# A change to a kernel

A Trainium2 kernel in Tile. Each change is traced through the code before it is run; then its result is given, and at the end why.

## The inputs

From the reference program:

~~~python
D_MODEL = 2048
BATCH = 1
SEQ = 1024
DEPTH = 2
HEAD_DIM = 128
WIDTH_A = D_MODEL // 2
WIDTH_B = D_MODEL // 2
N_HEADS_A = WIDTH_A // HEAD_DIM
N_HEADS_B = WIDTH_B // HEAD_DIM
CHUNK = 128
Q_BLOCK = 128
SSM_WIDTH = D_MODEL // 2
SSM_GROUP = 16
SSM_GROUPS = SSM_WIDTH // SSM_GROUP
SSM_STATE = 64
EPS = 1e-6
DT_MIN = 1e-3
DT_MAX = 1e-1
kernel_name = "hybrid_sgu_stickbreak_s5_adaln"
_drawn_inputs = setup_inputs
def setup_inputs(seed: int = 0) -> dict:
    key = jax.random.key(seed)
    ks = jax.random.split(key, 24)
    n_even = (DEPTH + 1) // 2
    n_odd = DEPTH // 2
    d = D_MODEL
    nrm = jax.random.normal
    w_in_ab_cols = 3 * WIDTH_A + 4 * WIDTH_B
    log_dt = jax.random.uniform(ks[20], (n_odd, SSM_GROUPS), minval=math.log(DT_MIN), maxval=math.log(DT_MAX))
    n_idx = jnp.arange(SSM_STATE, dtype=jnp.float32)
    return {
        "x": nrm(ks[0], (BATCH, SEQ, d)),
        "c": nrm(ks[1], (BATCH, d)),
        "ln_pre_g": 1.0 + 0.02 * nrm(ks[2], (DEPTH, d)),
        "ln_post_g": 1.0 + 0.02 * nrm(ks[3], (DEPTH, d)),
        "w_mod": nrm(ks[4], (DEPTH, d, 3 * d)) * d ** -0.5,
        "b_mod": 0.02 * nrm(ks[5], (DEPTH, 3 * d)),
        "w_in_ab": nrm(ks[6], (n_even, d, w_in_ab_cols)) * d ** -0.5,
        "w_out_ab": nrm(ks[7], (n_even, WIDTH_A + WIDTH_B, d)) * (WIDTH_A + WIDTH_B) ** -0.5,
        "sgu_norm_g": 1.0 + 0.02 * nrm(ks[8], (n_even, WIDTH_A)),
        "sgu_w": nrm(ks[9], (n_even, N_HEADS_A, CHUNK, CHUNK)) * CHUNK ** -0.5,
        "sgu_b": 1.0 + 0.02 * nrm(ks[10], (n_even, N_HEADS_A, CHUNK)),
        "w_in_ssm": nrm(ks[11], (n_odd, d, 2 * SSM_WIDTH)) * d ** -0.5,
        "w_out_ssm": nrm(ks[12], (n_odd, SSM_WIDTH, d)) * SSM_WIDTH ** -0.5,
        "lam_re": -0.5 + 0.01 * nrm(ks[13], (n_odd, SSM_GROUPS, SSM_STATE)),
        "lam_im": math.pi * n_idx + 0.01 * nrm(ks[14], (n_odd, SSM_GROUPS, SSM_STATE)),
        "b_re": nrm(ks[15], (n_odd, SSM_GROUPS, SSM_STATE, SSM_GROUP)) * (2 * SSM_GROUP) ** -0.5,
        "b_im": nrm(ks[16], (n_odd, SSM_GROUPS, SSM_STATE, SSM_GROUP)) * (2 * SSM_GROUP) ** -0.5,
        "c_re": nrm(ks[17], (n_odd, SSM_GROUPS, SSM_GROUP, SSM_STATE)) * (2 * SSM_STATE) ** -0.5,
        "c_im": nrm(ks[18], (n_odd, SSM_GROUPS, SSM_GROUP, SSM_STATE)) * (2 * SSM_STATE) ** -0.5,
        "d_skip": nrm(ks[19], (n_odd, SSM_WIDTH)),
        "log_dt": log_dt,
        "w_glu": nrm(ks[21], (n_odd, SSM_WIDTH, SSM_WIDTH)) * SSM_WIDTH ** -0.5,
        "b_glu": 0.02 * nrm(ks[22], (n_odd, SSM_WIDTH)),
    }
def setup_inputs(seed=0):
    import zlib
    import numpy as np
    out = dict(_drawn_inputs(seed))
    spreads = {}
    factors = {'ln_pre_g': 2.723,
     'ln_post_g': 3.915,
     'sgu_norm_g': 144.712,
     'sgu_b': 86.394,
     'lam_re': 200.0,
     'b_glu': 8.0,
     'lam_im': 16.772,
     'b_re': 30.496,
     'b_im': 27.74,
     'c_re': 28.632,
     'c_im': 30.802,
     'log_dt': 21.604}
    for name, (base, spread) in spreads.items():
        noise = np.random.default_rng([zlib.crc32(name.encode()), seed]).standard_normal(out[name].shape)
        drawn = base * np.exp(spread * noise) if base else spread * noise
        out[name] = __import__('jax').numpy.asarray(drawn.astype(out[name].dtype))
    for name, factor in factors.items():
        out[name] = (out[name] * factor).astype(out[name].dtype)
    return out
~~~

## The kernel

This version passes the check below. Parts that the changes do not touch are left out, as marked.

~~~python
import math
from contextlib import ExitStack, nullcontext
import concourse.bass as bass
import concourse.tile as tile
from concourse import mybir
from concourse._compat import with_exitstack
from concourse.masks import make_identity
F32 = mybir.dt.float32
F32R = mybir.dt.float32r
BF16 = mybir.dt.bfloat16
AF = mybir.ActivationFunctionType
ALU = mybir.AluOpType
PSUM = bass.MemoryType.PSUM
DRAM = bass.MemoryType.DRAM
D = 2048
L = 1024
KT = 16
HD = 128
EPS = 1e-6
PE = mybir.EngineType.PE
class TableOrder:
    def __init__(self, nc, tc):
        self.nc, self.tc = nc, tc
        self.group = None
        self.last = []
        self.first = None
    def begin(self, group):
        if group == self.group:
            return
        self.group = group
        self.prev = self.last[-8:]
        self.last = []
        self.first = None
        if group == "explog":
            with ExitStack() as st:
                for p in self.prev:
                    st.enter_context(self.tc.issue_after(p))
                r = self.nc.scalar.preload_act_table_set("natural_log_exp_and_others")
            self.first = r.ins
    def act(self, out, in_, func, **kw):
        with ExitStack() as st:
            if self.first is not None:
                st.enter_context(self.tc.issue_after(self.first))
            else:
                for p in self.prev:
                    st.enter_context(self.tc.issue_after(p))
            r = self.nc.scalar.activation(out, in_, func, **kw)
        if self.first is None:
            self.first = r.ins
        self.last.append(r.ins)
        return r
@with_exitstack
def hybrid_trunk(ctx: ExitStack, tc: tile.TileContext, x, c, ln_pre_g, ln_post_g, w_mod, b_mod,
                 w_in_ab, w_out_ab, sgu_norm_g, sgu_w, sgu_b, w_in_ssm, w_out_ssm,
                 lam_re, lam_im, b_re, b_im, c_re, c_im, d_skip, log_dt, w_glu, b_glu, out):
    nc = tc.nc
    V, S, G, T = nc.vector, nc.scalar, nc.gpsimd, nc.tensor
    dma = nc.sync.dma_start
    tab = TableOrder(nc, tc)
    def hi_prio(n=4000):
        return tc.high_priority(offset=min(n, tc.cur_priority))
    def pool(name, bufs=1, **kw):
        return tc.tile_pool(name=name, bufs=bufs, reuse_waits="tile", **kw)
    const = ctx.enter_context(tc.tile_pool(name="const", bufs=1))
    dram = ctx.enter_context(tc.tile_pool(name="dram", bufs=1, space=DRAM))
    wp = ctx.enter_context(tc.tile_pool(name="wp", bufs=3))
# ... lines 67 to 69 left out
    ps_t = ctx.enter_context(tc.tile_pool(name="ps_t", bufs=1, space=PSUM))
    ps_o = ctx.enter_context(tc.tile_pool(name="ps_o", bufs=1, space=PSUM))
# ... lines 72 to 75 left out
    cat_d = dram.tile([16, 128, L], F32, name="cat_d")
    x1_d = dram.tile([8, 128, D], F32, name="x1_d")
    gg_d = dram.tile([3, D], F32, name="gg_d")
    u_d = dram.tile([8, 128, 1024], F32, name="u_d")
    z_d = dram.tile([8, 128, L], F32, name="z_d")
    g_d = dram.tile([8, 128, L], F32, name="g_d")
    wb_d = dram.tile([8, 128, 2048], F32, name="wb_d")
    wc_d = dram.tile([8, 128, 8, 128], F32, name="wc_d")
    kk_d = dram.tile([64, 16, 256], F32, name="kk_d")
    et_d = dram.tile([8, 128, 8, 256], F32, name="et_d")
    ident = const.tile([128, 128], F32, name="ident")
    make_identity(nc, ident)
    ones = const.tile([128, 1], F32, name="ones")
    V.memset(ones, 1.0)
    cols = const.tile([128, 128], F32, name="cols")
    cond = const.tile([128, KT], F32, name="cond")
    asc = const.tile([128, 2, KT], F32, name="asc")
# ... lines 93 to 118 stand in the diff
    SGUG = cols[:, 112:120]
    BGLU = cols[:, 120:128]
    def rstd_from(ss, n, cnt, pool, name):
        r = pool.tile([128, n], F32, tag=name, name=name)
        v = pool.tile([128, n], F32, tag=name + "v", name=name + "v")
        t = pool.tile([128, n], F32, tag=name + "t", name=name + "t")
        V.tensor_scalar(out=v, in0=ss, scalar1=1.0 / cnt, scalar2=EPS, op0=ALU.mult, op1=ALU.add)
        tab.act(r, v, AF.Ln)
        tab.act(r, r, AF.Exp, scale=-0.5)
        V.tensor_tensor(out=t, in0=r, in1=r, op=ALU.mult)
        V.tensor_tensor(out=t, in0=t, in1=v, op=ALU.mult)
# ... lines 130 to 139 stand in the diff
            t = pool.tile([128, n], F32, tag="sct", name="sct")
            V.tensor_tensor(out=t, in0=ps_scale, in1=BSC[layer][:, ks], op=ALU.add)
            V.scalar_tensor_tensor(out=asc[:, layer, ks], in0=t, scalar=1.0, in1=GPRE[layer][:, ks],
                                   op0=ALU.add, op1=ALU.mult)
        if ps_shift is not None:
            V.tensor_tensor(out=shf[:, layer, ks], in0=ps_shift, in1=BSH[layer][:, ks], op=ALU.add)
    def matvec(acc, m, k):
        if k == 0:
            V.tensor_scalar(out=acc, in0=m, scalar1=cond[:, k:k + 1], scalar2=None, op0=ALU.mult)
        else:
            V.scalar_tensor_tensor(out=acc, in0=m, scalar=cond[:, k:k + 1], in1=acc, op0=ALU.mult, op1=ALU.add)
    RAW, SUB = 1024, 512
    def split(h, lo, r, eng=V):
        S.activation(h, r, AF.Copy)
        eng.tensor_tensor(out=lo, in0=r, in1=h, op=ALU.subtract)
    def load_raw(parts, ncols, dma=dma):
        raw = wp.tile([128, RAW], F32, tag="wraw", name="wraw")
        rv = raw.rearrange("p (k n) -> p k n", n=ncols)
        for k, c0, src in parts:
            dma(out=rv[:, k:k + src.shape[1], c0:c0 + src.shape[2]], in_=src)
        return raw
    st = {}
    def load_w(parts, ncols, eng=V, raw=None, dma_=dma):
        if raw is None:
            with hi_prio():
                raw = load_raw(parts, ncols, dma_)
        for i in range(RAW // SUB):
            with hi_prio():
                h = wp.tile([128, SUB], F32R, tag="whi", name="whi")
                lo = wp.tile([128, SUB], F32R, tag="wlo", name="wlo")
                split(h, lo, raw[:, i * SUB:(i + 1) * SUB], eng)
            yield h.rearrange("p (k n) -> p k n", n=ncols), lo.rearrange("p (k n) -> p k n", n=ncols)
    def mm3(ps, sh, sl, mh, ml, first, last):
        T.matmul(ps, sh, mh, start=first, stop=False)
        T.matmul(ps, sh, ml, start=False, stop=False)
        T.matmul(ps, sl, mh, start=False, stop=last)
    def gemm(nk, ncols, src, banks, evac, name, pre=None, eng=V):
        ps = [mm_tile(name) for _ in banks]
        kr, ks = RAW // ncols, SUB // ncols
        k0 = 0
        for ci in range(nk // kr):
            if pre is not None:
                pre(ci)
            for wh, wl in load_w(src(ci * kr, (ci + 1) * kr), ncols, eng):
                if k0 + ks < nk:
                    for kk in range(ks):
                        for b, (wd, f) in enumerate(banks):
                            mm3(ps[b][:, :wd], *f(k0 + kk, wh[:, kk], wl[:, kk]), k0 + kk == 0, False)
                else:
                    for b, (wd, f) in enumerate(banks):
                        for kk in range(ks):
                            mm3(ps[b][:, :wd], *f(k0 + kk, wh[:, kk], wl[:, kk]), k0 + kk == 0, kk == ks - 1)
                        with hi_prio():
                            evac(b, ps[b])
                k0 += ks
# ... lines 195 to 197 left out
    def src_ab(s0, s1, h):
        def src(k0, k1):
            if s1 is None:
                return [(0, 0, w7[:, k0:k1, s0, h * 128:(h + 2) * 128])]
            return [(0, i * 128, w7[:, k0:k1, s, h * 128:(h + 1) * 128]) for i, s in enumerate((s0, s1))]
        return src
    def opT(k, wh, wl, cb, hf):
        cs = slice(cb * 128, (cb + 1) * 128)
        return wh[:, cs], wl[:, cs], hTh[hf][:, k, :], hTl[hf][:, k, :]
    def banks_T(halves):
        return [(512, lambda k, wh, wl, cb=cb, hf=hf: opT(k, wh, wl, cb, hf)) for cb in range(2) for hf in halves]
    def banks_N(hf):
        res = []
        for t in range(4):
            def f(k, wh, wl, t=t):
                s = slice(t * 128, (t + 1) * 128)
                return hTh[hf][:, k, s], hTl[hf][:, k, s], wh, wl
            res.append((256, f))
        return res
    first = ((6, None), (3, 4), (0, 2))
    pq_stack = ctx.enter_context(ExitStack())
    pq = pq_stack.enter_context(pool("pq"))
    pu = pq_stack.enter_context(pool("pu"))
    pv = pq_stack.enter_context(pool("pv"))
    wv0 = w_mod[0].rearrange("(k p) n -> p k n", p=128)
    def perm(t):
        return t.rearrange("p (j n) -> p n j", j=8)
    def new_bz():
        st["bz"] = [pq.tile([128, L], F32, tag=f"bz{i}", name=f"bz{i}") for i in range(2)]
    def new_qk():
        st["q"], st["k"] = (pq.tile([128, L], F32, tag=n, name=n) for n in "qk")
    def new_uz():
        st["u"], st["z"] = (pu.tile([128, L], F32, tag=n, name=n) for n in ("u", "zg"))
    def evac_bz(cb, hf, ps):
        S.activation(perm(st["bz"][cb])[:, hf * 64:(hf + 1) * 64, :], ps.rearrange("p (n j) -> p n j", j=8), AF.Copy)
    def evac_qk(cb, hf, ps):
        S.activation(st["qk"[cb]][:, hf * 512:(hf + 1) * 512], ps, AF.Copy,
                     scale=(1.0 / math.sqrt(HD) if cb == 0 else 1.0))
    def evac_uz(cb, hf, ps):
        S.activation(st["uz"[cb]][:, hf * 512:(hf + 1) * 512], ps, AF.Copy)
    def proj_T(h, s0, s1, ev, name, halves=((0, 1),), eng=V):
        for hs in halves:
            def evac(b, ps, hs=hs):
                cb, hf = divmod(b, len(hs))
                ev(cb, hs[hf], ps)
            gemm(KT, 256, src_ab(s0, s1, h), banks_T(hs), evac, f"{name}{h}e", None, eng)
    def new_v():
        st["av"] = pv.tile([128, 8, 128], F32, tag="av", name="av")
        st["v"] = pv.tile([128, 8, 128], F32, tag="v", name="v", bufs=2)
    def proj_v(h, hf):
        av, v = st["av"], st["v"]
        def evac(b, ps):
            S.activation(av[:, hf * 4 + b, :], ps[:, 0:128], AF.Copy)
# ... lines 251 to 263 stand in the diff
                S.activation(junk, xt[:, t, :], AF.Square, accum_out=ss[:, t:t + 1])
            r = rstd_from(ss, 4, D, p0, f"r{n}")
            for t in range(4):
                if t % 2:
# ... lines 268 to 274 stand in the diff
            for i in range(4):
                T.transpose(pz[:, i * 128:(i + 1) * 128], xt[:, i, cs], ident)
            sc, sh = asc[:, 0, k:k + 1], shf[:, 0, k:k + 1]
            hi = hTh[hf][:, k, :]
            S.activation(hi, pz, AF.Identity, scale=sc, bias=sh)
            full = xt[:, :, cs]
# ... lines 281 to 340 stand in the diff
                last = dma(out=xb[:, t, :], in_=x[0, (4 + t) * 128:(5 + t) * 128, :])
        x_norm(xb, rb[:, 0:2048], 1)
        hTh[1] = big_tile(1, [128, KT, 512], F32R, "hTh1")
        hTl[1] = big_tile(1, [128, KT, 512], F32R, "hTl1")
        new_v()
        proj_v(0, 0)
        xbank = [ps_z.tile([128, 512], F32, tag="z", name="xT") for _ in range(2)]
        with hi_prio():
            for k in range(KT):
                h_tile(1, k, xb, xbank[k % 3] if k % 3 < 2 else ps_t.tile([128, 512], F32, tag="t", name="xT"))
        proj_T(0, *first[0], evac_bz, "bz", ((1,),))
        proj_T(0, *first[1], evac_qk, "qk", ((1,),))
        proj_v(0, 1)
    with pool("pa") as pa, pool("pst") as pst, pool("pat", 2) as pat, ExitStack() as pm_stack:
        pm = pm_stack.enter_context(pool("pm"))
        rows2 = pm.tile([128, 512], F32, tag="mraw", name="rows2", bufs=4)[0:64, 0:128]
        for i in range(2):
            dma(out=rows2[16 * i:16 * i + 16], in_=flat_rows(b_mod[i, 4096:6144], 16))
        dma(out=rows2[32:64], in_=ln_post_g.rearrange("l (r p) -> (l r) p", p=128))
        ps2 = ps_t.tile([128, 64], F32, tag="t", name="cols_ps")
        T.transpose(ps2, rows2, ident[0:64, 0:64])
# ... lines 362 to 367 left out
        def mod_chunk(layer, n0):
            acc = pm.tile([128, 512], F32, tag="macc", name="macc")
            wv = w_mod[layer].rearrange("(k p) n -> p k n", p=128)
            for k in range(KT):
                m = pm.tile([128, 512], F32, tag="mraw", name="mraw", bufs=4)
                dma(out=m, in_=wv[:, k, n0:n0 + 512])
                matvec(acc, m, k)
            part, q = n0 // D, (n0 % D) // 512
            row = part == 2 or (layer == 1 and part == 1)
            if row:
                ps = ps_t.tile([128, 4], F32, tag="t", name="gate_ps")
                col_sums(ps, acc, 4)
                r = layer if part == 2 else 2
                g = gates[:, r * 16 + q * 4:r * 16 + q * 4 + 4]
                ks = slice(q * 4, (q + 1) * 4)
                V.tensor_tensor(out=g, in0=ps, in1=(GATEB if part == 2 else BSC)[layer][:, ks], op=ALU.add)
                V.scalar_tensor_tensor(out=g, in0=g, scalar=0.0 if part == 2 else 1.0,
                                       in1=(GPOST if part == 2 else GPRE)[layer][:, ks], op0=ALU.add, op1=ALU.mult)
            else:
                ps = ps_t.tile([128, 4], F32, tag="t", name="cs")
                col_sums(ps, acc, 4)
                scale_shift(layer, slice(q * 4, (q + 1) * 4), ps if part == 1 else None, ps if part == 0 else None, pm)
        def sgu_scale(h):
            av = st["av"]
            ss = pa.tile([128, 8], F32, tag="ssg", name="ssg")
            jk = pa.tile([128, 128], BF16, tag="sgj", name="sgj")
            for t in range(8):
                S.activation(jk, av[:, t, :], AF.Square, accum_out=ss[:, t:t + 1])
            r = rstd_from(ss, 8, HD, pa, "rsg")
            V.tensor_tensor(out=av, in0=av, in1=r.unsqueeze(2).to_broadcast([128, 8, 128]), op=ALU.mult)
        def sgu_mix(h):
            av = st["av"]
            with hi_prio():
                wr = pa.tile([128, 128], F32, tag="sw", name="sw")
                G.dma_start(out=wr, in_=sgu_w[0, h])
                G.affine_select(out=wr, in_=wr, pattern=[[-1, 128]], base=0, channel_multiplier=1,
                                compare_op=ALU.is_ge, fill=0.0)
                pw = ps_t.tile([128, 128], F32, tag="t", name="sgw")
                T.transpose(pw, wr, ident)
# ... lines 407 to 409 left out
                G.dma_start(out=bb, in_=sgu_b[0, h].partition_broadcast(128))
            s = pa.tile([128, L], F32, tag="sg", name="sg")
            st["s"] = s
            for hf in range(2):
                pz = ps_z.tile([128, 512], F32, tag="z", name="sg_ps")
                for i in range(4):
                    T.matmul(pz[:, i * 128:(i + 1) * 128], av[:, hf * 4 + i, :], wt, start=True, stop=True)
                V.scalar_tensor_tensor(out=s[:, hf * 512:(hf + 1) * 512].rearrange("p (a b) -> p a b", a=4),
                                       in0=pz.rearrange("p (a b) -> p a b", a=4), scalar=SGUG[:, h:h + 1],
                                       in1=bb.unsqueeze(1).to_broadcast([128, 4, 128]), op0=ALU.mult, op1=ALU.add)
        def sgu_out(h):
            u, z, s = st["u"], st["z"], st["s"]
# ... lines 422 to 424 left out
            dma(out=cat_d[h], in_=u)
        def attention(h):
            q, kT, v, bz = st["q"], st["k"], st["v"], st["bz"][h % 2]
            for i in range(8):
                nk = (i + 1) * 128
                units = [(512, nk), (0, 512)] if nk > 512 else [(0, nk)]
                oT = ps_o.tile([128, 128], F32, tag="o", name="oT")
                carry = 0.0
                nb_done = 0
                for (k0, k1) in units:
                    w = k1 - k0
                    diag = k1 == nk
                    z = ps_z.tile([128, 512], F32, tag="z", name="z")
                    T.matmul(z[:, :w], q[:, i * 128:(i + 1) * 128], kT[:, k0:k1], start=True, stop=True)
                    a = pat.tile([128, 512], F32, tag="sp", name="sp")
                    tab.act(a[:, :w], z[:, :w], AF.Abs)
                    tab.act(a[:, :w], a[:, :w], AF.Exp, scale=-1.0)
                    tab.act(a[:, :w], a[:, :w], AF.Ln, bias=1.0)
                    V.scalar_tensor_tensor(out=a[:, :w], in0=z[:, :w], scalar=0.0, in1=a[:, :w], op0=ALU.max, op1=ALU.add)
                    if diag:
                        G.affine_select(out=a[:, w - 128:w], in_=a[:, w - 128:w], pattern=[[-1, 128]], base=0,
                                        channel_multiplier=1, compare_op=ALU.is_gt, fill=0.0)
                    b = pat.tile([128, 512], F32, tag="wt", name="wt")
                    rev = slice(None, None, -1)
                    V.tensor_tensor_scan(out=b[:, :w][:, rev], data0=ones.to_broadcast([128, w]), data1=a[:, :w][:, rev],
# ... lines 450 to 542 left out
    with pool("pb") as pb:
        gg = pb.tile([128, D], F32, name="gg0")
        dma(out=gg, in_=gg_d[0].partition_broadcast(128))
        arow = pb.tile([128, D], F32, name="arow")
        dma(out=arow, in_=gg_d[2].partition_broadcast(128))
# ... lines 548 to 558 left out
        for hf in range(2):
# ... lines 560 to 582 left out
            s1 = pb.tile([128, 4, 4], F32, tag="s1", name="s1", bufs=2)
            for b in range(4):
# ... lines 585 to 599 left out
                rb = rstd_from(sb, 1, D, pb, "rb")
# ... lines 601 to 625 left out
    with pool("pc") as pc:
        def stage(ps, dst, tag="stg"):
# ... lines 628 to 640 left out
        def proj_z(cg, halves, pre=None):
# ... lines 642 to 648 left out
            def evac(b, ps):
                cb, hf = divmod(b, len(halves))
# ... lines 651 to 654 left out
        def s5_block(b):
# ... lines 656 to 660 left out
            for q in range(2):
                wb = pc.tile([128, 4, 2, 128], F32, tag="wb", name="wb", bufs=2)
                dma(out=wb.rearrange("p a b c -> p (a b c)"), in_=wb_d[b][:, q * 1024:(q + 1) * 1024])
                et = pc.tile([128, 4, 2, 128], F32, tag="et", name="et", bufs=2)
# ... lines 665 to 684 left out
            def mul(o, x_, y_):
                V.tensor_tensor(out=o, in0=x_, in1=y_, op=ALU.mult)
            for q in range(2):
                gs_ = slice(q * 4, (q + 1) * 4)
                wb, et = wbs[q], ets[q]
                er, s1 = et[:, :, 0, :], et[:, :, 1, :]
# ... lines 691 to 742 left out
    with pool("pe") as pe:
# ... lines 744 to 755 left out
        for cg in range(4):
            def evac(b, ps, cg=cg):
                cb, hf = divmod(b, 2)
# ... lines 759 to 776 left out
        dma(out=gg, in_=gg_d[1].partition_broadcast(128))
# ... lines 778 to 823 left out
def s5_prep(nc, tc, tab, const, pst, ps_t, ps_o, ident, dma, lam_re, lam_im, b_re, b_im, c_re, c_im,
            d_skip, log_dt, wb_d, wc_d, kk_d, et_d):
    V, S, G, T = nc.vector, nc.scalar, nc.gpsimd, nc.tensor
# ... lines 827 to 829 left out
    def small(shape, name):
        cnt[0] += 1
        return pools[0].tile(shape, F32, tag=f"s5{name}", name=f"s5{name}{cnt[0]}")
    def mul(o, a, b):
        V.tensor_tensor(out=o, in0=a, in1=b, op=ALU.mult)
    def add(o, a, b, op=ALU.add):
        V.tensor_tensor(out=o, in0=a, in1=b, op=op)
    def lin(o, a, m, c0):
        V.tensor_scalar(out=o, in0=a, scalar1=m, scalar2=c0, op0=ALU.mult, op1=ALU.add)
    CRI = small([128, 2, 32], "CRI")
    dcol = small([32, 32], "dcol")
    eye2 = small([32, 16], "eye2")
    t3 = small([128, 32], "t3")
    e8 = small([128, 2, 32], "e8")
# ... lines 844 to 856 left out
    dma(out=lr, in_=lam_re[0].rearrange("(r g) p -> r (g p)", g=2))
    dma(out=li, in_=lam_im[0].rearrange("(r g) p -> r (g p)", g=2))
    dma(out=ldt, in_=log_dt[0].rearrange("(r g) -> r g", g=2))
    dma(out=lr64, in_=lam_re[0])
    dma(out=dt64, in_=log_dt[0].unsqueeze(1))
    dma(out=d32, in_=d_skip[0].rearrange("(r x) -> r x", x=32))
    def g2(t):
        return t.rearrange("r (g p) -> r g p", g=2)
    tab.begin("explog")
    tab.act(ldt, ldt, AF.Exp)
    tab.act(dt64, dt64, AF.Exp)
    dtb = ldt.unsqueeze(2).to_broadcast([32, 2, 64])
    mag, th, tk, sn, cs, qd = (small(N1, n) for n in ("mag", "th", "tk", "sn", "cs", "qd"))
    V.tensor_tensor(out=g2(mag), in0=g2(lr), in1=dtb, op=ALU.mult)
    tab.act(mag, mag, AF.Exp)
    m64 = small([64, 2, 64], "m64")
    V.tensor_scalar(out=lr64, in0=lr64, scalar1=dt64, scalar2=None, op0=ALU.mult)
    for i in range(2):
        tab.act(m64[:, i, :], lr64, AF.Exp)
    V.tensor_tensor(out=g2(th), in0=g2(li), in1=dtb, op=ALU.mult)
    MG = 12582912.0
    V.tensor_scalar(out=tk, in0=th, scalar1=1.0 / (2 * math.pi), scalar2=MG, op0=ALU.mult, op1=ALU.add)
    V.tensor_scalar(out=tk, in0=tk, scalar1=MG, scalar2=None, op0=ALU.subtract)
# ... lines 880 to 883 left out
        V.scalar_tensor_tensor(out=th, in0=tk, scalar=-cc, in1=th, op0=ALU.mult, op1=ALU.add)
    V.tensor_scalar(out=th, in0=th, scalar1=0.25, scalar2=None, op0=ALU.mult)
# ... lines 886 to 888 left out
    for c0 in (1.0 / f(5), -1.0 / f(3)):
        mul(sn, sn, qd)
        V.tensor_scalar(out=sn, in0=sn, scalar1=c0, scalar2=None, op0=ALU.add)
    mul(sn, sn, qd)
    V.scalar_tensor_tensor(out=sn, in0=sn, scalar=1.0, in1=th, op0=ALU.add, op1=ALU.mult)
    lin(cs, qd, -1.0 / f(10), 1.0 / f(8))
    for c0 in (-1.0 / f(6), 1.0 / f(4), -0.5):
        mul(cs, cs, qd)
        V.tensor_scalar(out=cs, in0=cs, scalar1=c0, scalar2=None, op0=ALU.add)
    mul(cs, cs, qd)
    V.tensor_scalar(out=cs, in0=cs, scalar1=1.0, scalar2=None, op0=ALU.add)
    for _ in range(2):
        mul(qd, sn, sn)
        V.scalar_tensor_tensor(out=sn, in0=sn, scalar=2.0, in1=cs, op0=ALU.mult, op1=ALU.mult)
        lin(cs, qd, -2.0, 1.0)
    ar, ai, den, cr, ci, t1 = (small(N1, n) for n in ("ar", "ai", "den", "cr", "ci", "t1"))
    mul(ar, mag, cs)
# ... lines 906 to 909 left out
    V.reciprocal(out=den, in_=den)
    nr = tk
    V.tensor_scalar(out=nr, in0=ar, scalar1=1.0, scalar2=None, op0=ALU.subtract)
# ... lines 913 to 918 left out
    add(ci, ci, t1, ALU.subtract)
    mul(ci, ci, den)
    ptr = ps_t.tile([128, 8, 32], F32, tag="t", name="s5t")
    for i, t in enumerate((ar, ai, cs, sn, cr, ci)):
        T.transpose(ptr[:, i, :], t, ident[0:32, 0:32])
    T.transpose(ptr[:, 6:8, :].rearrange("p a b -> p (a b)"), m64.rearrange("g a p -> g (a p)"), ident[0:64, 0:64])
# ... lines 925 to 927 left out
    ptr = ps_t.tile([32, 32], F32, tag="t", name="s5d")
    T.transpose(ptr, d32, ident[0:32, 0:32])
    V.tensor_copy(dcol, ptr)
# ... lines 931 to 933 left out
    add(eye2, ident[0:32, 0:16], ident[0:32, 16:32])
    for _ in range(3):
        mul(mag8, mag8, mag8)
    def csq(o, a):
        mul(t3, a[0], a[0])
        mul(t4, a[1], a[1])
        V.scalar_tensor_tensor(out=o[1], in0=a[0], scalar=2.0, in1=a[1], op0=ALU.mult, op1=ALU.mult)
        add(o[0], t3, t4, ALU.subtract)
# ... lines 942 to 950 left out
    csq(pair(e8), (ER, EI))
    csq(pair(e8b), pair(e8))
    csq(pair(e8), pair(e8b))
    renorm(pair(e8))
    V.memset(pw[:, 0, 0, :], 1.0)
    V.memset(pw[:, 1, 0, :], 0.0)
    for i in range(8):
        p_, q_ = (pw[:, 0, i, :], pw[:, 1, i, :]), (pw[:, 0, i + 1, :], pw[:, 1, i + 1, :])
        mul(t3, p_[0], AR)
        mul(t4, p_[1], AI)
        add(q_[0], t3, t4, ALU.subtract)
        mul(t3, p_[0], AI)
        mul(t4, p_[1], AR)
        add(q_[1], t3, t4)
    def gm(o, a, b):
        G.tensor_tensor(out=o, in0=a, in1=b, op=ALU.mult)
    def ga(o, a, b, op=ALU.add):
        G.tensor_tensor(out=o, in0=a, in1=b, op=op)
    s5c.close()
    yield mag8
# ... lines 971 to 980 stand in the diff
                for r in range(4):
                    gg = (p0 + r) * 2
                    G.dma_start(out=cl[(ri * 4 + r) * 16:(ri * 4 + r + 1) * 16],
                                in_=src[0, gg:gg + 2].rearrange("g c p -> c g p"))
            pc_ = ps_t.tile([128, 128], F32, tag="t", name="c_ps")
            T.transpose(pc_, cl.rearrange("p a b -> p (a b)"), ident)
            ct = small([128, 2, 4, 16], "cT")
            V.tensor_copy(ct.rearrange("p i a b -> p (i a b)"), pc_)
        Cr, Ci = (ct[:, i, p0 % 4:p0 % 4 + NP, :] for i in range(2))
        NB = [128, NP, 16]
        br, bi = small(NB, "br"), small(NB, "bi")
        G.dma_start(out=br, in_=b_re[0, 2 * p0:2 * (p0 + NP)].rearrange("(r g) p c -> (g p) r c", g=2))
        G.dma_start(out=bi, in_=b_im[0, 2 * p0:2 * (p0 + NP)].rearrange("(r g) p c -> (g p) r c", g=2))
        bbr, bbi = small(NB, "bbr"), bi
        ta = t3.rearrange("p (r c) -> p r c", c=16)
        crb = CR[:, psl].unsqueeze(2).to_broadcast(NB)
        cib = CI[:, psl].unsqueeze(2).to_broadcast(NB)
        mul(bbr, br, crb)
        mul(ta, bi, cib)
        add(bbr, bbr, ta, ALU.subtract)
# ... lines 1001 to 1003 left out
        bd = small([128, 2, NP, 2, 16], "bd")
        V.memset(bd, 0.0)
        for ri, t in enumerate((bbr, bbi)):
            for h in range(2):
                hs = slice(h * 64, (h + 1) * 64)
                V.tensor_copy(bd[hs, ri, :, h, :], t[hs])
        Tr, Ti = small([128, NP, 8, 16], "Tr"), small([128, NP, 8, 16], "Ti")
        tb = small([128, 9, 16], "tb")
        cAr, cAi = small([128, NP, 9, 16], "cAr"), small([128, NP, 9, 16], "cAi")
        for r in range(NP):
            pr_ = pw[:, 0, :, p0 + r].unsqueeze(2)
            pi_ = pw[:, 1, :, p0 + r].unsqueeze(2)
            p8r, p8i = (t[:, 7::-1].to_broadcast([128, 8, 16]) for t in (pr_, pi_))
            vr, vi = (t[:, r, :].unsqueeze(1).to_broadcast([128, 8, 16]) for t in (bbr, bbi))
            gm(Tr[:, r], p8r, vr)
            gm(tb[:, 0:8], p8i, vi)
            ga(Tr[:, r], Tr[:, r], tb[:, 0:8], ALU.subtract)
# ... lines 1021 to 1023 left out
            p9r, p9i = (t.to_broadcast([128, 9, 16]) for t in (pr_, pi_))
            vr, vi = (t[:, r, :].unsqueeze(1).to_broadcast([128, 9, 16]) for t in (Cr, Ci))
            gm(cAr[:, r], p9r, vr)
            gm(tb, p9i, vi)
            ga(cAr[:, r], cAr[:, r], tb, ALU.subtract)
            gm(cAi[:, r], p9r, vi)
            gm(tb, p9i, vr)
            V.scalar_tensor_tensor(out=cAi[:, r], in0=cAi[:, r], scalar=-1.0, in1=tb, op0=ALU.mult, op1=ALU.subtract)
        def write_wb(r):
            wbs = small([128, 2, 2, 2, 64], "wb")
            pt = ps_t.tile([128, 2, 2, 64], F32, tag="t", name="wb_ps")
            for ri, t in enumerate((Tr, Ti)):
                T.transpose(pt[:, ri].rearrange("p a b -> p (a b)"), t[:, r].rearrange("p a b -> p (a b)"), ident)
            for ri in range(2):
                V.tensor_copy(wbs[:, :, 0, ri, :], pt[:, ri])
                S.activation(wbs[:, :, 1, 1 - ri, :], pt[:, ri], AF.Copy, scale=-1.0 if ri == 0 else 1.0)
            dma(out=wb_d[b][:, (g0 + 2 * r) * 256:(g0 + 2 * r + 2) * 256], in_=wbs.rearrange("p a b c d -> p (a b c d)"))
        write_wb(0)
        for ri, t in enumerate((cAr, cAi)):
            for h in range(2):
                dma(out=wc_d[b][ri * 64:(ri + 1) * 64, g0 + h:g0 + 2 * NP:2, :],
                    in_=t[h * 64:(h + 1) * 64, :, 1:9, :].rearrange("p r a c -> p r (a c)"))
        for r in range(NP):
            pk = ps_o.tile([32, 128], F32, tag="o", name="k_ps")
            T.matmul(pk, bd[:, 0, r].rearrange("p a c -> p (a c)"), cAr[:, r, 0:8, :].rearrange("p a c -> p (a c)"),
# ... lines 1049 to 1089 stand in the diff
                    in_=et[h * 64:(h + 1) * 64].rearrange("p r a n -> p r (a n)"))
        yield None
    s5b.close()
_INS = ["x", "c", "ln_pre_g", "ln_post_g", "w_mod", "b_mod", "w_in_ab", "w_out_ab", "sgu_norm_g", "sgu_w", "sgu_b",
        "w_in_ssm", "w_out_ssm", "lam_re", "lam_im", "b_re", "b_im", "c_re", "c_im", "d_skip", "log_dt", "w_glu",
        "b_glu"]
_OUTS = [((1, 1024, 2048), "float32")]
def kernel(**inputs):
    import numpy as _np
    import concourse.bacc as _bacc
    import concourse.tile as _tile
    from concourse import mybir as _mybir
    from concourse.bass_utils import run_bass_kernel_spmd as _run
    nc = _bacc.Bacc("TRN2", target_bir_lowering=False, num_devices=1, dynamic_dma_scratch_size=1024)
    arrays, args = {}, []
    for name in _INS:
        a = _np.ascontiguousarray(inputs[name])
        arrays[f"in_{name}_dram"] = a
        args.append(nc.dram_tensor(f"in_{name}_dram", a.shape, _mybir.dt.from_np(a.dtype), kind="ExternalInput").ap())
    for i, (shape, dtype) in enumerate(_OUTS):
# ... lines 1110 to 1115 left out
~~~

## The check

Each version is built for the chip and then run in the instruction-level simulator with its race detector on. The run must end, and the outputs must be finite and agree with the reference within bounds. A version can fail by a data race, a semaphore race, a deadlock, NaN or inf, wrong values, a read of memory that it has not written, or a refusal by the build. The simulator fills memory that was never written with NaN and refuses most reads of bytes that still belong to an earlier tile. Tile gives a tile its slot at its first write; tiles of one tag take their slots in the order in which the code first writes them, while other ready work may be reordered; a deadlock over slots is found when the kernel is built.

## Change 1, to the kernel above

~~~diff
--- before.py
+++ after.py
@@ -93,26 +93,31 @@
     shf = const.tile([128, 2, KT], F32, name="shf")
     def flat_rows(v, n):
         return v.rearrange("(r p) -> r p", p=128)[0:n]
-    sel = const.tile([128, 1], F32, name="sel")
+    sel = const.tile([128, 2], F32, name="sel")
     V.memset(sel, 0.0)
     for j in range(4):
-        V.memset(sel[32 * j:32 * j + 1], 1.0)
+        V.memset(sel[32 * j:32 * j + 1, j // 2:j // 2 + 1], 1.0)
     xa = big_tile(1, [128, 4, D], F32, "xa")
+    tab.begin("explog")
     with tc.tile_pool(name="p0r", bufs=1) as p0r:
         rows = p0r.tile([128, 128], F32, name="rows")
-        G.dma_start(out=rows[0:16], in_=flat_rows(c[0], 16))
-        G.dma_start(out=rows[16:48], in_=ln_pre_g.rearrange("l (r p) -> (l r) p", p=128))
+        S.dma_start(out=rows[0:16], in_=flat_rows(c[0], 16))
         for i in range(2):
-            G.dma_start(out=rows[48 + 32 * i:80 + 32 * i], in_=flat_rows(b_mod[i, 0:4096], 32))
-        G.dma_start(out=rows[112:120], in_=flat_rows(sgu_norm_g[0], 8))
-        G.dma_start(out=rows[120:128], in_=flat_rows(b_glu[0], 8))
+            S.dma_start(out=rows[48 + 32 * i:80 + 32 * i], in_=flat_rows(b_mod[i, 0:4096], 32))
+        S.dma_start(out=rows[16:48], in_=ln_pre_g.rearrange("l (r p) -> (l r) p", p=128))
+        S.dma_start(out=rows[112:120], in_=flat_rows(sgu_norm_g[0], 8))
+        S.dma_start(out=rows[120:128], in_=flat_rows(b_glu[0], 8))
         for t in range(4):
             dma(out=xa[:, t, :], in_=x[0, t * 128:(t + 1) * 128, :])
         pst = ps_t.tile([128, 128], F32, tag="t", name="cols_ps")
         T.transpose(pst, rows, ident)
         V.tensor_copy(cols, pst)
-    tab.begin("silu")
-    tab.act(cond, cols[:, 0:16], AF.Silu)
+        sig = p0r.tile([128, KT], F32, name="sig")
+        with hi_prio():
+            tab.act(sig, cols[:, 0:16], AF.Exp, scale=-1.0)
+            V.tensor_scalar(out=sig, in0=sig, scalar1=1.0, scalar2=None, op0=ALU.add)
+            V.reciprocal(out=sig, in_=sig)
+            V.tensor_tensor(out=cond, in0=cols[:, 0:16], in1=sig, op=ALU.mult)
     GPRE = (cols[:, 16:32], cols[:, 32:48])
     BSH = (cols[:, 48:64], cols[:, 80:96])
     BSC = (cols[:, 64:80], cols[:, 96:112])
@@ -130,10 +135,10 @@
         V.tensor_scalar(out=t, in0=t, scalar1=-0.5, scalar2=1.5, op0=ALU.mult, op1=ALU.add)
         V.tensor_tensor(out=r, in0=r, in1=t, op=ALU.mult)
         return r
-    def col_sums(ps, acc, n, by=None):
+    def col_sums(ps, acc, n):
         for i in range(n):
           with hi_prio():
-            T.matmul(ps[:, i:i + 1], acc[:, i * 128:(i + 1) * 128], ones if by is None else by, start=True, stop=True)
+            T.matmul(ps[:, i:i + 1], acc[:, i * 128:(i + 1) * 128], ones, start=True, stop=True)
     def scale_shift(layer, ks, ps_scale, ps_shift, pool):
         n = ks.stop - ks.start
         if ps_scale is not None:
@@ -251,13 +256,13 @@
             st["v_done"] = S.activation(v[:, hf * 4 + b, :], ps[:, 128:256], AF.Copy).ins
         gemm(KT, 256, src_ab(1, 5, h), banks_N(hf), evac, f"v{h}e")
     with pool("p0") as p0:
-        tab.begin("explog")
         rb = big_tile(1, [128, 8192], F32, "raw0")
+        ring2 = p0.tile([128, 4, D], F32, tag="xb", name="ring2")
         hTh[0] = big_tile(0, [128, KT, 512], F32R, "hTh0")
         hTl[0] = big_tile(0, [128, KT, 512], F32R, "hTl0")
         condb = pq.tile([128, KT, 32], F32, tag="q", name="condb")
-        V.tensor_copy(condb, cond.unsqueeze(2).to_broadcast([128, KT, 32]))
-        sums = [pu.tile([128, 2, 512], F32, tag=n, name=f"sums_{n}") for n in ("u", "zg")]
+        with hi_prio():
+            V.tensor_copy(condb, cond.unsqueeze(2).to_broadcast([128, KT, 32]))
         def x_norm(xt, junk, n):
             ss = p0.tile([128, 4], F32, tag=f"ss{n}", name=f"ss{n}")
             for t in range(4):
@@ -268,7 +273,6 @@
                     V.tensor_scalar(out=xt[:, t, :], in0=xt[:, t, :], scalar1=r[:, t:t + 1], scalar2=None, op0=ALU.mult)
                 else:
                     S.activation(xt[:, t, :], xt[:, t, :], AF.Copy, scale=r[:, t:t + 1])
-        x_norm(xa, p0.tile([128, 4, D], F32, tag="xb", name="junk0")[:, 0, :], 0)
         ps6 = [mm_tile("first") for _ in range(4)] + [ps_z.tile([128, 512], F32, tag="z", name="first") for _ in range(2)]
         def h_tile(hf, k, xt, pz):
             cs = slice(k * 128, (k + 1) * 128)
@@ -281,60 +285,87 @@
             S.activation(full, pz.rearrange("p (a b) -> p a b", a=4), AF.Identity, scale=sc, bias=sh)
             V.tensor_tensor(out=hTl[hf][:, k, :].rearrange("p (a b) -> p a b", a=4), in0=full,
                             in1=hi.rearrange("p (a b) -> p a b", a=4), op=ALU.subtract)
-        nm = [0]
-        def mod_cols(c0, n):
-            kn = 2048 // n
-            for k0 in range(0, KT, kn):
-                m = rb[:, (nm[0] % 4) * 2048:(nm[0] % 4 + 1) * 2048].rearrange("p (k n) -> p k n", k=kn)
-                nm[0] += 1
-                last = dma(out=m, in_=wv0[:, k0:k0 + kn, c0:c0 + n])
-                yield k0, kn, m, last
-        for kb, (ka, kz) in enumerate(((0, 1), (1, 2), (2, 4), (4, 8), (8, 12), (12, 16))):
-            n = (kz - ka) * 128
-            prow = ps_o.tile([128, 512], F32, tag="o", name="mrow")
-            for k0, kn, m, last in mod_cols(D + ka * 128, n):
-                with hi_prio():
-                    for k in range(k0, k0 + kn):
-                        j = k % 4
-                        T.matmul(prow[32 * j:32 * j + 32, 0:n], condb[:, k, :], m[:, k - k0, :], start=k < 4, stop=k >= 12)
-            srow = sums[1][:, kb % 2, 0:n]
-            with hi_prio():
-                S.activation(srow, prow[:, 0:n], AF.Copy)
-            acc = sums[0][:, kb % 2, 0:n]
-            for k0, kn, m, last in mod_cols(ka * 128, n):
-                for k in range(k0, k0 + kn):
-                    matvec(acc, m[:, k - k0, :], k)
-            pcs = ps_o.tile([128, 8], F32, tag="o", name="cs")
-            col_sums(pcs[:, 0:kz - ka], srow, kz - ka, sel)
-            col_sums(pcs[:, 4:4 + kz - ka], acc, kz - ka)
-            scale_shift(0, slice(ka, kz), pcs[:, 0:kz - ka], pcs[:, 4:4 + kz - ka], p0)
-            with hi_prio():
-                for k in range(ka, kz):
-                    h_tile(0, k, xa, ps_t.tile([128, 512], F32, tag="t", name="xT"))
-            if kb == 0:
-                with hi_prio(), tc.issue_after(last.ins):
-                    raws = [load_raw(src_ab(*first[0], 0)(0, 4), 256)]
-            if kb < 2:
-                continue
-            if kb == 2:
-                with hi_prio(), tc.issue_after(last.ins):
-                    raws += [load_raw(src_ab(*f_, 0)(0, 4), 256) for f_ in first[1:]]
-            for gi, (s0, s1) in enumerate(first):
-                k0 = kz - 4
-                src = src_ab(s0, s1, 0)(k0, k0 + 4)
-                for wh, wl in load_w(src, 256, V, raws[gi] if kb == 2 else None, G.dma_start):
-                    for kk in range(2):
-                        for cb in range(2):
-                            mm3(ps6[gi * 2 + cb], *opT(k0 + kk, wh[:, kk], wl[:, kk], cb, 0), k0 + kk == 0, k0 + kk == KT - 1)
-                    k0 += 2
+        NB = 8
+        chunk, raws, wpair = {}, {}, {}
+        hd = ps_o.tile([128, 512], F32, tag="o", name="mrow")
+        prow = hd[:, 0:256]
+        def load_chunks(b, half):
+            for i in range(2):
+                slot = (4 * b + 2 * half + i + 4) % 8
+                m = rb[:, slot * 2048:(slot + 1) * 2048] if slot < 4 else ring2[:, slot - 4, :]
+                m = m.rearrange("p (k n) -> p k n", k=8)
+                c0 = (i * D) + b * 256
+                st["last"] = dma(out=m, in_=wv0[:, half * 8:half * 8 + 8, c0:c0 + 256])
+                chunk[b, half, i] = m
+        def sums(b, half):
+            for k in range(0, 8, 2):
+                for j in range(4):
+                    m = chunk[b, half, 1 - j // 2]
+                    kk = half * 8 + k + j % 2
+                    T.matmul(prow[32 * j:32 * j + 32], condb[:, kk, :], m[:, k + j % 2, :],
+                             start=kk < 2, stop=kk >= KT - 2)
+        def load_raws(b):
+            for gi, f_ in enumerate(first):
+                raws[gi] = load_raw(src_ab(*f_, 0)(2 * b, 2 * b + 4), 256, G.dma_start)
+        def split_w(b, gi):
+            h = wp.tile([128, SUB], F32R, tag="whi", name="whi")
+            lo = wp.tile([128, SUB], F32R, tag="wlo", name="wlo")
+            split(h, lo, raws[gi][:, (b % 2) * SUB:(b % 2 + 1) * SUB])
+            wpair[gi] = [t.rearrange("p (k n) -> p k n", n=256) for t in (h, lo)]
+        def first_mm(b, kk, gi, w):
+            k = 2 * b + kk
+            for cb in range(2):
+                mm3(ps6[gi * 2 + cb], *opT(k, w[0][:, kk], w[1][:, kk], cb, 0), k == 0, k == KT - 1)
+        def h0(k):
+            h_tile(0, k, xa, ps_t.tile([128, 512], F32, tag="t", name="xT"))
+        with hi_prio():
+            x_norm(xa, rb[:, 6144:8192], 0)
+        load_raws(0)
+        for b in range(2):
+            for half in range(2):
+                load_chunks(b, half)
+        order = {mybir.EngineType.PE, mybir.EngineType.Activation, mybir.EngineType.DVE, mybir.EngineType.SP}
+        with tc.manual_schedule(engines=order), hi_prio():
+            for b in range(NB):
+                old = dict(wpair)
+                sums(b, 0)
+                if b + 2 < NB:
+                    load_chunks(b + 2, 0)
+                if b:
+                    for gi in range(3):
+                        first_mm(b - 1, 0, gi, old[gi])
+                sums(b, 1)
+                if b + 2 < NB:
+                    load_chunks(b + 2, 1)
+                srow = pu.tile([128, 256], F32, tag="u", name="srow")
+                S.activation(srow, prow, AF.Copy)
+                if b:
+                    first_mm(b - 1, 1, 0, old[0])
+                ks = slice(2 * b, 2 * b + 2)
+                cs = hd[:, 256:260].rearrange("p (k s) -> p k s", s=2)
+                for i in range(2):
+                    T.matmul(cs[:, i, :], srow[:, i * 128:(i + 1) * 128], sel, start=True, stop=True)
+                scale_shift(0, ks, cs[:, :, 0], cs[:, :, 1], p0)
+                split_w(b, 0)
+                h0(2 * b)
+                for gi in (1, 2):
+                    if b:
+                        first_mm(b - 1, 1, gi, old[gi])
+                    split_w(b, gi)
+                h0(2 * b + 1)
+                if b % 2 and b + 1 < NB:
+                    load_raws(b + 1)
         new_bz()
         new_qk()
         new_uz()
         evs = (evac_bz, evac_qk, evac_uz)
         for gi in range(3):
-            for cb in range(2):
-                with hi_prio():
+            with hi_prio():
+                for kk in range(2):
+                    first_mm(NB - 1, kk, gi, wpair[gi])
+                for cb in range(2):
                     evs[gi](cb, 0, ps6[gi * 2 + cb])
+        last = st["last"]
         xb = p0.tile([128, 4, D], F32, tag="xb", name="xb")
         for t in range(4):
             with tc.issue_after(last.ins):
@@ -971,10 +1002,58 @@
     NP = 2
     s5b = ExitStack()
     pools[0] = s5b.enter_context(tc.tile_pool(name="s5b", bufs=1, reuse_waits="tile"))
+    def powers(p0):
+        fin, crs = small([128, 2, 4, 16], "fin"), small([128, 2, 4, 8], "crs")
+        em, tp = small([128, 2, 4, 1], "em"), small([128, 4, 8], "tp")
+        V.tensor_copy(em[:, :, :, 0], e8[:, :, p0:p0 + 4])
+        for t, n in ((fin, 16), (crs, 8)):
+            V.memset(t[:, 0, :, 0:1], 1.0)
+            V.memset(t[:, 1, :, 0:1], 0.0)
+            m = 1
+            while m < n:
+                emr, emi = (em[:, i].to_broadcast([128, 4, m]) for i in range(2))
+                o_r, o_i = t[:, 0, :, m:2 * m], t[:, 1, :, m:2 * m]
+                s_r, s_i = t[:, 0, :, 0:m], t[:, 1, :, 0:m]
+                tt = tp[:, :, 0:m]
+                mul(o_r, s_r, emr)
+                mul(tt, s_i, emi)
+                add(o_r, o_r, tt, ALU.subtract)
+                mul(o_i, s_r, emi)
+                mul(tt, s_i, emr)
+                add(o_i, o_i, tt)
+                e_r, e_i = em[:, 0], em[:, 1]
+                x_, y_, w_ = tp[:, :, 0:1], tp[:, :, 1:2], tp[:, :, 2:3]
+                mul(x_, e_r, e_r)
+                mul(y_, e_i, e_i)
+                mul(w_, e_r, e_i)
+                add(e_r, x_, y_, ALU.subtract)
+                add(e_i, w_, w_)
+                m *= 2
+        return fin, crs
+    def cmul(o_r, o_i, fin, crs, tmp):
+        shp = [128, 8, 16]
+        def v3(t):
+            return t.rearrange("p (a b) -> p a b", b=16)
+        for r in range(NP):
+            tt = tmp[:, r]
+            f_r, f_i = (fin[:, i, r].unsqueeze(1).to_broadcast(shp) for i in range(2))
+            c_r, c_i = (crs[:, i, r].unsqueeze(2).to_broadcast(shp) for i in range(2))
+            mul(v3(o_r[:, r]), f_r, c_r)
+            mul(tt, f_i, c_i)
+            add(v3(o_r[:, r]), v3(o_r[:, r]), tt, ALU.subtract)
+            mul(v3(o_i[:, r]), f_r, c_i)
+            mul(tt, f_i, c_r)
+            add(v3(o_i[:, r]), v3(o_i[:, r]), tt)
+    zero = small([128, 2, 64], "cl").rearrange("p a b -> p (a b)")
+    V.memset(zero, 0.0)
+    for i in range(8):
+        dma(out=kk_d[8 * i:8 * i + 8, :, 0:128].rearrange("g c x -> (g c) x"), in_=zero)
     for bq in range(32 // NP):
         p0 = bq * NP
         b, g0 = p0 // 4, (p0 % 4) * 2
         psl = slice(p0, p0 + NP)
+        if p0 % 4 == 0:
+            efin, ecrs = powers(p0)
         if p0 % 4 == 0:
             cl = small([128, 2, 64], "cl")
             for ri, src in enumerate((c_re, c_im)):
@@ -1049,41 +1128,14 @@
                      start=True, stop=False)
             T.matmul(pk, bd[:, 1, r].rearrange("p a c -> p (a c)"), cAi[:, r, 0:8, :].rearrange("p a c -> p (a c)"),
                      start=False, stop=True)
-            kst = small([32, 256], "kst")
-            V.memset(kst[:, 0:128], 0.0)
-            V.tensor_copy(kst[:, 128:256], pk)
-            V.scalar_tensor_tensor(out=kst[:, 128:144], in0=eye2, scalar=dcol[:, p0 + r:p0 + r + 1],
-                                   in1=kst[:, 128:144], op0=ALU.mult, op1=ALU.add)
-            dma(out=kk_d[2 * (p0 + r):2 * (p0 + r) + 2].rearrange("g c x -> (g c) x"), in_=kst)
+            kst = small([32, 128], "kst")
+            V.tensor_copy(kst, pk)
+            V.scalar_tensor_tensor(out=kst[:, 0:16], in0=eye2, scalar=dcol[:, p0 + r:p0 + r + 1],
+                                   in1=kst[:, 0:16], op0=ALU.mult, op1=ALU.add)
+            dma(out=kk_d[2 * (p0 + r):2 * (p0 + r) + 2, :, 128:256].rearrange("g c x -> (g c) x"), in_=kst)
+        write_wb(1)
         et = small([128, NP, 2, 128], "et")
-        em = small([128, 2, NP, 1], "em")
-        tc_ = small([128, NP, 64], "tc")
-        V.memset(et[:, :, 0, 0:1], 1.0)
-        V.memset(et[:, :, 1, 0:1], 0.0)
-        V.tensor_copy(em[:, 0, :, 0], e8[:, 0, psl])
-        V.tensor_copy(em[:, 1, :, 0], e8[:, 1, psl])
-        m = 1
-        while m < 128:
-            emr, emi = (em[:, i].to_broadcast([128, NP, m]) for i in range(2))
-            o_r, o_i = et[:, :, 0, m:2 * m], et[:, :, 1, m:2 * m]
-            s_r, s_i = et[:, :, 0, 0:m], et[:, :, 1, 0:m]
-            tt = tc_[:, :, 0:m]
-            mul(o_r, s_r, emr)
-            mul(tt, s_i, emi)
-            add(o_r, o_r, tt, ALU.subtract)
-            mul(o_i, s_r, emi)
-            mul(tt, s_i, emr)
-            add(o_i, o_i, tt)
-            if 2 * m < 128:
-                e_r, e_i = em[:, 0], em[:, 1]
-                x_, y_, w_ = tc_[:, :, 0:1], tc_[:, :, 1:2], tc_[:, :, 2:3]
-                mul(x_, e_r, e_r)
-                mul(y_, e_i, e_i)
-                mul(w_, e_r, e_i)
-                add(e_r, x_, y_, ALU.subtract)
-                add(e_i, w_, w_)
-            m *= 2
-        write_wb(1)
+        cmul(et[:, :, 0, :], et[:, :, 1, :], efin[:, :, p0 % 4:p0 % 4 + NP], ecrs[:, :, p0 % 4:p0 % 4 + NP], Tr)
         for top in range(2):
             for h in range(2):
                 dma(out=et_d[b][top * 64:(top + 1) * 64, g0 + h:g0 + 2 * NP:2, :],
~~~

### Trace

1. Hunks in order.
 - `sel` becomes [128,2]; the `rows` loads move from Pool to the ACT queue; Silu becomes Exp, add, reciprocal and multiply into `cond`, with a new `sig` tile.
 - `col_sums` loses `by`.
 - Phase 0: `ring2` (tag "xb"), one PSUM tile `hd` (tag "o"), `srow` (tag "u"), eight blocks of two k columns in `manual_schedule`, split pairs in "whi"/"wlo", raws in "wraw".
 - s5: `powers`/`cmul` replace the doubling loop; `kk_d` left halves are zeroed once; `kst` shrinks to [32,128]; `write_wb(1)` moves up.

2. Condition vector. Row loads cover 0:16, 48:80, 80:112, 16:48, 112:120 and 120:128, so all 128 rows are written before the transpose. `cond` = c/(1+exp(-c)), which is Silu. `sig` is written by the Exp before its in-place uses. For c near normal, exp(-c) stays finite. `tab.begin("explog")` is now first, with `self.prev` empty; `self.first` is the preload, so every `tab.act` has an edge.

3. Does `sel` pick the right rows? Memsets put 1.0 at rows 0 and 32 in column 0, rows 64 and 96 in column 1. In `sums`, `1 - j // 2` gives chunk i=1 (`c0 = D + b*256`, scale) for j=0,1 and i=0 (shift) for j=2,3. `kk = half*8 + k + j%2`: j=0 sums even k, j=1 odd k. All 32 rows of a quadrant are equal because `condb` broadcasts, so one row each suffices. `cs[:, i, 0]` is scale and `cs[:, i, 1]` shift, as `scale_shift(0, ks, cs[:, :, 0], cs[:, :, 1], p0)` expects.

4. Accumulation bits in `hd`. `start=kk < 2` is true once per j, at half 0, k=0; the following six (k=2,4,6 and half 1) add, and `stop` falls at kk 14 or 15. The Trainium skill says a first matmul clears its bank over the quadrants it writes, so the four j groups are independent. The `cs` matmuls write columns 256:260 of the same bank on all quadrants with `start=True`, which would clear open sums. None are open: they read `srow`, copied after `sums(b,1)`. The second `cs` start clears bits, not the first's data. Next block, `sums(b+1,0)` writes the bank while DVE may read `cs`; this is one tile and one bank, where Tile serialises two engines.

5. Chunk ring. slot = (4b+2half+i+4)%8. b=0 takes 4,5,6,7 (`ring2`), b=1 takes 0..3 (`rb`), b=2 takes 4..7 again. `load_chunks(b+2, 0)` follows `sums(b, 0)` and hits that same half's slots, so the write-after-read dependence points backwards. Last load is b=7 in trip b=5. Each slot holds 8*256=2048 columns. The `x_norm` junk `rb[:, 6144:8192]` is slot 3, loaded only for b=1 half 1, written later in the code; ordering by overlap of `rb` holds it.

6. `xb` shares tag "xb" with `ring2`. Its first write waits for `ring2`'s last reader, `sums(6,1)`. Those loads sit on SP behind `st["last"]`; what PE still needs for b=7 is already issued, and raws come by Pool. No cycle.

7. Weight slots, "wraw" with 3 buffers. `load_raws(0)` fills three with k 0..3; b=0 splits columns 0:512, b=1 splits 512:1024. At b=1 `load_raws(2)` comes after all three splits; at b=5 `load_raws(6)` loads k 12..15. At b=7 the guard `b + 1 < NB` stops it.

8. "whi"/"wlo", 3 buffers. Could `split_w(b,0)` need a slot whose reader comes later? Its slot belongs to old[0], read by `first_mm(b-1,0,0)` and `first_mm(b-1,1,0)`; both precede. For gi 1 and 2, `first_mm(b-1, 1, gi, old[gi])` stands directly before `split_w(b, gi)`. For b=0 the slots are empty. `old = dict(wpair)` keeps the old lists when entries are replaced. The manual order is therefore consistent with slot release.

9. Matmul coverage: k=2b+kk runs 0..13 inside via b-1, and 14,15 in the closing loop with `NB - 1`, before `evs`. Start at k 0, stop at 15. `hTh[0][:, k]` for k=2b-2, 2b-1 was made in trip b-1. Loop orders across engines in one trip: PE sums, ACT `srow`, PE `cs`, DVE `asc`, ACT split, PE transposes, ACT Identity, DVE subtract. Each depends on earlier code only, so per-engine code order has no cycle. The "t" bank is released by the previous `h0`'s two activations.

10. Tag "u": eight `srow` then `u`, and "q": `condb` then `q`; each later first write follows all reads in code. "o": `hd` is last read in b=7's `scale_shift`, before any `oT` or `pk`.

11. Space: `ring2` has the size of the removed `junk0` tile under the same tag. s5b drops tc (512 B) and half of kst (512 B), and adds fin 512 B, crs 256 B, tp 128 B and a little em; no net growth.

12. `powers`: fin doubles at m=1,2,4,8 to e^0..e^15; em is squared four times, to e8^16. crs then doubles at 1,2,4 with em=e^16, giving e^(16a). `tp` needs 8 columns at m=8: exact fit. In `cmul`, position 16a+b gets fin[b]*crs[a] = e^(16a+b), the former `et` content, written over all 128 columns. `efin` made at p0%4==0 serves slices 0:2 and 2:4 of its four.

13. `Tr` as scratch: its bytes are overwritten with products. Does a reader remain? Both transposing `write_wb(0)` and `write_wb(1)` now precede `cmul`, and `pk` reads `bd` and `cAr`. DVE waits on PE's transposes by tile dependence. The next `Tr` is a new tile in the slot.

14. `kk_d`: 8 DMAs of 8 groups*16=128 rows by 128 columns zero the left half of all 64 groups; `kst` writes columns 128:256 for two groups per pair, 32 pairs. The diagonal term moves from 128:144 to 0:16 of `kst`, consistent. The zero tile shares tag "cl"; the next `cl` waits for its DMAs.

15. Left out: `big_tile`, `mm_tile` definitions and the `kk_d` readers; nothing printed conflicts. How `manual_schedule` behaves is the main uncertainty.

16. Weighing: no fault found. Riskiest access is the `cs` matmul sharing `hd`'s bank with `prow`; `S.activation(srow, prow, AF.Copy)` before it closes that. The forecast is a pass.

Verdict before the run: it passes the check (chance of passing: 84 in 100).

### Result

The version passed the check.

## Why change 1 passed

A near version produced NaN or inf:

~~~text
NonfiniteError: dt.float32@wt_2093_set:[[512, 128], [1, 128]]_acted has 4106 nonfinite elements, 25.06103515625%
~~~

From that version to this one:

~~~diff
--- before.py
+++ after.py
@@ -319,10 +319,10 @@
         def h0(k):
             h_tile(0, k, xa, ps_t.tile([128, 512], F32, tag="t", name="xT"))
+        with hi_prio():
+            x_norm(xa, rb[:, 6144:8192], 0)
         load_raws(0)
         for b in range(2):
             for half in range(2):
                 load_chunks(b, half)
-        with hi_prio():
-            x_norm(xa, rb[:, 6144:8192], 0)
         order = {mybir.EngineType.PE, mybir.EngineType.Activation, mybir.EngineType.DVE, mybir.EngineType.SP}
         with tc.manual_schedule(engines=order), hi_prio():
~~~

The tightest place is the scratch of `x_norm(xa, rb[:, 6144:8192], 0)`. Its Square activations write `junk`, which is ring slot 3. `load_chunks(1, 1)` fills slot (4+2+1+4)%8 = 3 with chunk (1,1,1): k rows 8 to 15 of the scale columns from D+256.

In this version the `x_norm` call stands before the load loop. Tile tracks dependencies in code order, so that load comes after the scratch writes, and `sums(1, 1)` reads weights.

In the near version the same call stood after the loop. Tile then ordered the load first, the squares second and the sums last. This was no race: it was a faithfully ordered overwrite. The PE summed squares of `xa[:, 3, :]`, the last scratch write, as `w_mod` values, spoiling the scale of columns 256 to 511.

Those scales feed `h_tile`, the projections and the attention scores. The message reports 4106 nonfinite elements in the activated `wt` tile. Overflow of an exponential fed by the spoiled scores is the likely last link; that line is left out. The deciding rule comes from the code and Tile's code-order dependencies: a shared buffer's scratch use must precede the load whose data is still to be read.

The trace in hindsight. Step 5 decided it: it found that the junk is slot 3 and that its load is "written later in the code". Two statements are false. Step 5's "loaded only for b=1 half 1": b=3, 5 and 7 load slot 3 too, for example (12+2+1+4)%8 = 3; b=1 is the first. Step 4's "the following six (k=2,4,6 and half 1) add": each j has eight matmuls, one start and seven adds. Neither changes the verdict. Step 16 ranked the `cs` bank above the scratch, the place the near run broke. The result settles step 15's doubt about `manual_schedule` for this build and simulator run; on the chip it is not run.

To carry over. When scratch borrows a slot of a preloaded ring, compute which load fills that slot and check that the scratch use stands in code before that load or after the last read of its data. Automatic ordering faithfully preserves a wrong code order.
